# A change to a kernel

A Trainium2 kernel in Tile. Each change is traced through the code before it is run; then its result is given, and at the end why.

## The inputs

From the reference program:

~~~python
D_MODEL = 1024
BATCH = 1
SEQ = 512
DEPTH = 1
RET_HEADS = 4
RET_DK = 128
RET_DV = 256
RET_CHUNK = 128
ROPE_BASE = 10000.0
MOBA_HEADS = 8
MOBA_DH = 64
MOBA_BLOCK = 256
MOBA_TOPK = 3
MOBA_QBLOCK = 64
FFN_HIDDEN = ((8 * D_MODEL + 3 * 256 - 1) // (3 * 256)) * 256
RET_QK = RET_HEADS * RET_DK
RET_V = RET_HEADS * RET_DV
MOBA_W = MOBA_HEADS * MOBA_DH
IN_SPLITS = (RET_QK, RET_QK, RET_V, RET_V, MOBA_W, MOBA_W, MOBA_W, D_MODEL, D_MODEL)
IN_COLS = sum(IN_SPLITS)
RMS_EPS = 1e-6
GN_EPS = 1e-5
NEG = -1e30
kernel_name = "hybrid_retention_moba_block"
_drawn_inputs = setup_inputs
def setup_inputs(seed: int = 0) -> dict:
    key = jax.random.key(seed)
    ks = jax.random.split(key, 12)
    def w(k, shape, fan_in):
        return jax.random.normal(k, shape, jnp.float32) * fan_in ** -0.5
    def gain(k, shape):
        return 1.0 + 0.02 * jax.random.normal(k, shape, jnp.float32)
    return {
        "x": jax.random.normal(ks[0], (BATCH, SEQ, D_MODEL), jnp.float32),
        "norm1_w": gain(ks[1], (DEPTH, D_MODEL)),
        "w_in": w(ks[2], (DEPTH, D_MODEL, IN_COLS), D_MODEL),
        "q_norm_w": gain(ks[3], (DEPTH, MOBA_DH)),
        "k_norm_w": gain(ks[4], (DEPTH, MOBA_DH)),
        "w_ret_out": w(ks[5], (DEPTH, RET_V, D_MODEL), RET_V),
        "w_moba_out": w(ks[6], (DEPTH, MOBA_W, D_MODEL), MOBA_W),
        "w_o": w(ks[7], (DEPTH, D_MODEL, D_MODEL), D_MODEL),
        "norm2_w": gain(ks[8], (DEPTH, D_MODEL)),
        "w_ffn_gate": w(ks[9], (DEPTH, D_MODEL, FFN_HIDDEN), D_MODEL),
        "w_ffn_up": w(ks[10], (DEPTH, D_MODEL, FFN_HIDDEN), D_MODEL),
        "w_ffn_down": w(ks[11], (DEPTH, FFN_HIDDEN, D_MODEL), FFN_HIDDEN),
    }
def setup_inputs(seed=0):
    import zlib
    import numpy as np
    out = dict(_drawn_inputs(seed))
    spreads = {}
    factors = {'norm1_w': 3.57, 'q_norm_w': 8.0, 'k_norm_w': 8.0, 'norm2_w': 4.235}
    for name, (base, spread) in spreads.items():
        noise = np.random.default_rng([zlib.crc32(name.encode()), seed]).standard_normal(out[name].shape)
        drawn = base * np.exp(spread * noise) if base else spread * noise
        out[name] = __import__('jax').numpy.asarray(drawn.astype(out[name].dtype))
    for name, factor in factors.items():
        out[name] = (out[name] * factor).astype(out[name].dtype)
    return out
~~~

## The kernel

This version passes the check below. Parts that the changes do not touch are left out, as marked.

~~~python
from contextlib import ExitStack
import numpy as np
import concourse.bass as bass
import concourse.tile as tile
from concourse import mybir
from concourse._compat import with_exitstack
F32 = mybir.dt.float32
F32R = mybir.dt.float32r
BF = mybir.dt.bfloat16
AF = mybir.ActivationFunctionType
ALU = mybir.AluOpType
AX = mybir.AxisListType
P = 128
S = 512
D = 1024
KT = D // P
NT = S // P
RH = 4
RDK = 128
RDV = 256
MH = 8
MDH = 64
FH = 2816
FT = FH // P
RMS_EPS = 1e-6
GN_EPS = 1e-5
NEG = -1e30
C_RQ, C_RK, C_RV, C_RG, C_MQ, C_MK, C_MV, C_GA, C_GB = np.cumsum(
    [0, 512, 512, 1024, 1024, 512, 512, 512, 1024]).tolist()
PAIRS = 45
SINGLES = 9
AHEAD = (3, 4)
FAHEAD = (4, 6)
STARTERS = 2
EXTRA = 0
ORDER = (("rg", 0), ("rk", 0), ("rv", 0), ("gb", 0), ("rk", 1), ("rv", 1), ("rg", 1), ("gb", 1), ("b", 0), ("b", 1), ("ga", 0), ("a", 0), ("ga", 1), ("a", 1))
WRQ = (0, 0)
RLAG = (1, 2, 3)
SLAG = (1, 1, 1)
ROT = 1
MOT = 0
LATE = 1
RNORM = 4
QKS = 4
RGATE = (2, 0)
SUMS = 2
ATT = (2, 4)
OAHEAD = (4, 6)
SLACK = 1000
MARGIN = 0
HLAG = 1
LLAG = 1
CHUNKS = (6, 8, 8)
LEADS = {6: 4, 8: 3}
K_ID, K_ONE, K_NEG, K_TRI, K_GM, K_GN, K_COS, K_SIN = 0, 128, 256, 384, 512, 528, 544, 1056
K_ALL = 1568
V_N1, V_N2, V_Q, V_K = 0, 8, 16, 17
V_ALL = 18
def weight_plan():
    units = []
    def feat(blocks):
        assert len(blocks) % 16 == 0
        for i in range(0, len(blocks), 16):
            units.append(("F", blocks[i:i + 16]))
    def group(name, col, kts):
        return [(name, k * P, col) for k in range(kts)]
    def wino(name1, col1, name2, col2):
        quarters = ((name1, col1, 0), (name2, col2, 0), (name2, col2, 4), (name1, col1, 4))
        units.append(("W", [(n, (k0 + k) * P, c + i * P) for n, c, k0 in quarters for i in (0, 1) for k in range(4)]))
    units += [("M", (C_MQ, 0)), ("M", (C_MQ, 4)), ("M", (C_MK, 0)), ("M", (C_MK, 4)), ("X", C_MV)]
    for name, i in ORDER:
        if name == "rg":
            units.append(("X", C_RG + 512 * i))
        elif name == "rv":
            units.append(("X", C_RV + 512 * i))
        elif name == "rk" and WRQ[i]:
            wino("w_in", C_RQ + 256 * i, "w_in", C_RK + 256 * i)
        elif name == "rk":
            feat(sum([group("w_in", c + (2 * i + h) * P, KT) for h in (0, 1) for c in (C_RQ, C_RK)], []))
        elif name == "a":
            feat(sum([group("w_ret_out", (4 * i + ct) * P, KT) for ct in range(4)], []))
        elif name == "b":
            feat(sum([group("w_moba_out", (4 * i + ct) * P, 4) for ct in range(4)], []))
        else:
            c = {"ga": C_GA, "gb": C_GB}[name] + 512 * i
            wino("w_in", c + 256, "w_in", c)
    feat(sum([group("w_o", ct * P, KT) for ct in range(KT)], []))
    for c in range(len(CHUNKS)):
        for f in chunk_tiles(c)[::2]:
            wino("w_ffn_gate", f * P, "w_ffn_up", f * P)
        feat([("w_ffn_down", f * P, ct * P) for ct, f in down_order(c) if ct is not None])
    return units
def chunk_tiles(c):
    return range(sum(CHUNKS[:c]), sum(CHUNKS[:c + 1]))
def down_order(c):
    fs = list(chunk_tiles(c))
    lead = LEADS[len(fs)]
    order = [(0, f) for f in fs[:-2]] + [(None, None)]
    order += [(ct, f) for ct in range(1, lead) for f in fs[:-2]]
    order += [(ct, f) for ct in range(lead) for f in fs[-2:]]
    return order + [(ct, f) for ct in range(lead, KT) for f in fs]
WP = ("B11", "T1", "T2", "B21", "B22", "T3", "T4")
WLOAD = {"B11": (0,), "T1": (1, 0), "B22": (2,), "B21": (3,), "T3": (2, 1)}
WSUM = {"T2": ("B22", "T1"), "T4": ("B21", "T2")}
WUSES = {"B11": 1, "T1": 2, "B22": 2, "B21": 2, "T3": 1, "T2": 2, "T4": 1}
@with_exitstack
def hybrid_block(ctx: ExitStack, tc: tile.TileContext, wall, xin, cin, out):
    nc = tc.nc
    plan = weight_plan()
    NU = len(plan)
    cp = ctx.enter_context(tc.tile_pool(name="consts", bufs=1))
    sp = ctx.enter_context(tc.tile_pool(name="acts", bufs=SINGLES))
    bp = ctx.enter_context(tc.tile_pool(name="pairs", bufs=PAIRS))
    tp = ctx.enter_context(tc.tile_pool(name="small", bufs=2))
    dp = ctx.enter_context(tc.tile_pool(name="spill", bufs=1, space=bass.MemoryType.DRAM))
    pp = ctx.enter_context(tc.tile_pool(name="psum", bufs=8, space=bass.MemoryType.PSUM))
    ctx.enter_context(tc.manual_schedule())
    def act(name, dt=F32):
        return sp.tile([P, 512], dt, name=name, tag="a")
    def big(name, dt=F32):
        return bp.tile([P, 1024], dt, name=name, tag="b")
    def halves(name, dt=F32):
        t = big(name, dt)
        return t[:, :512], t[:, 512:]
    def small(name, n, bufs=2):
        return tp.tile([P, n], F32, name=name, tag=name, bufs=bufs)
    uid = [0]
    def nm(s):
        uid[0] += 1
        return f"{s}_{uid[0]}"
    def main_ps():
        return pp.tile([P, 512], F32, name=nm("pm"), tag="bank")
    def side_ps():
        return pp.tile([P, 512], F32, name=nm("ps"), tag="bank")
    A = nc.scalar
    load = {"pe": 0.0, "dve": 0.0}
    class Paced:
        def __init__(self, engine, cost):
            self.engine, self.cost = engine, cost
        def __getattr__(self, name):
            f = getattr(self.engine, name)
            def call(out, *args, **kw):
                self.cost(max(x.free_size() for x in (out, *args) if hasattr(x, "free_size")))
                return f(out, *args, **kw)
            return call
    def dve_cost(n):
        load["dve"] += 70 + 1.08 * n
    def pe_cost(n):
        load["pe"] += max(n, 128) * 0.42
    V, T = Paced(nc.vector, dve_cost), Paced(nc.tensor, pe_cost)
    class Piece:
        def __init__(self, high, low, hlag, llag):
            self.high, self.low, self.h, self.l = high, low, None, None
            self.hlag, self.llag, self.age = hlag, hlag + llag, 0
            self.due()
        def due(self):
            if self.h is None and self.age >= self.hlag:
                self.h = self.high()
            if self.l is None and self.age >= self.llag:
                self.l = self.low(self.h)
            return self.l is not None
        def step(self):
            self.age += 1
            return self.due()
        def finish(self):
            while not self.step():
                pass
        def __getitem__(self, idx):
            self.finish()
            return self.h[idx], self.l[idx]
    later_q = []
    def later(n, f):
        later_q.append([n, f])
    def later_step():
        for e in later_q:
            e[0] -= 1
        while any(e[0] <= 0 for e in later_q):
            e = next(e for e in later_q if e[0] <= 0)
            later_q.remove(e)
            e[1]()
    raw, uses = {}, {}
    pieces = {}
    porder, loads = [], []
    chunk = 0
    for u, (kind, _) in enumerate(plan):
        w = kind in "WX"
        loads += [(u, q, tuple(chunk + x for x in c)) for q, c in
                  (WLOAD.items() if w else ((i, (i,)) for i in range(2)))]
        chunk += 4 if w else 2
        if u >= STARTERS:
            porder += [(u, q) for q in (WP if w else range(2))]
    wstate = {"next": 0, "live": 0, "cap": AHEAD, "load": 0}
    wwait = []
    def load_w(parts=1):
        if wstate["load"] >= len(loads):
            return []
        u, q, cs = loads[wstate["load"]]
        wstate["load"] += 1
        t = raw[u, q] = big(f"raw{u}_{q}")
        uses[u, q] = WUSES.get(q, 1)
        n = 1024 // parts
        def part(i):
            s = slice(i * n, (i + 1) * n)
            nc.sync.dma_start(t[:, s], wall[cs[0], :, s])
            for c in cs[1:]:
                nc.gpsimd.dma_start(t[:, s], wall[c, :, s], accum_op=ALU.add)
        return [lambda i=i: part(i) for i in range(parts)]
    def used(r):
        uses[r] -= 1
        if not uses[r]:
            del raw[r]
            if r[1] not in WSUM:
                for f in load_w():
                    f()
    def piece_emit():
        u, q = r = porder[wstate["next"]]
        wstate["next"] += 1
        wstate["live"] += 1
        if q in WSUM:
            a, b = ((u, x) for x in WSUM[q])
            raw[r] = big(f"wt{u}_{q}")
            uses[r] = WUSES[q]
            V.tensor_tensor(raw[r], raw[a], raw[b], ALU.add)
            used(a)
            used(b)
        src = raw[r]
        def high():
            h = big(f"wh{u}_{q}", F32R)
            A.copy(h, src)
            return h
        def low(h):
            l = big(f"wl{u}_{q}", F32R)
            V.tensor_tensor(l, src, h.bitcast(F32), ALU.subtract)
            used(r)
            return l
        p = Piece(high, low, HLAG if q in WSUM else 0, LLAG)
        pieces[u, q] = p
        wwait.append(p)
    def ready(u, q):
        return all((u, x) in raw for x in WSUM.get(q, (q,)))
    def advance(n):
        later_step()
        for p in list(wwait):
            if p.step():
                wwait.remove(p)
        load["dve"] = max(load["dve"], load["pe"] - SLACK)
        for _ in range(n):
            if wstate["next"] < len(porder) and ready(*porder[wstate["next"]]) and (
                    wstate["live"] < wstate["cap"][0] or (
                    wstate["live"] < wstate["cap"][1] and load["dve"] < load["pe"] - MARGIN)):
                piece_emit()
    def piece(u, q):
        while (u, q) not in pieces:
            for p in list(wwait):
                if p.step():
                    wwait.remove(p)
            if ready(*porder[wstate["next"]]):
                piece_emit()
        return pieces[u, q]
    def piece_done(u, q):
        wstate["live"] -= 1
        del pieces[u, q]
    def blk(u, i, n=1):
        q, j = divmod(i, 8)
        return piece(u, q)[:, j * P:(j + n) * P]
    def mm3(ps, st, mv, start, stop, skip=False):
        (sh, sl), (mh, ml) = st, mv
        T.matmul(ps, lhsT=sh, rhs=mh, start=start, stop=False, skip_group_check=skip)
        T.matmul(ps, lhsT=sh, rhs=ml, start=False, stop=False, skip_group_check=skip)
        T.matmul(ps, lhsT=sl, rhs=mh, start=False, stop=stop, skip_group_check=skip)
    waiting = []
    def settle():
        for p in list(waiting):
            if p.step():
                waiting.remove(p)
    def split(name, src, scale=None, lag=0):
        lows = []
        def high():
            h, l = halves(name, F32R)
            lows.append(l)
            if scale is None:
                A.copy(h, src)
            else:
                A.activation(h, src, AF.Copy, scale=scale)
            return h
        def low(h):
            l = lows[0]
            if scale is None:
                V.tensor_tensor(l, src, h.bitcast(F32), ALU.subtract)
            else:
                V.scalar_tensor_tensor(l, src, scale, h.bitcast(F32), ALU.mult, ALU.subtract)
            return l
        p = Piece(high, low, lag, SLAG[2])
        waiting.append(p)
        return p
    def rsqrt(name, v, n, bufs=2):
        s = small(name + "_s", n)
        y = small(name + "_y", n, bufs)
        t = small(name + "_t", n)
        A.activation(s, v, AF.Sqrt)
        V.reciprocal(y, s)
        V.tensor_tensor(t, y, y, ALU.mult)
        V.tensor_tensor(t, t, v, ALU.mult)
        V.tensor_scalar(t, t, -0.5, 1.5, ALU.mult, ALU.add)
        V.tensor_tensor(y, y, t, ALU.mult)
        return y
    warm = cp.tile([P, 1], F32, name="warm")
    V.memset(warm, 1.0)
    A.activation(warm, warm, AF.Sqrt)
    vec = cp.tile([P, V_ALL], F32, name="vec")
    cst = cp.tile([P, K_COS], F32, name="cst")
    xv, xt, first = big("xv"), {}, []
    xt[0] = xv[:, V_ALL:V_ALL + S]
    for k in range(0, KT, 2):
        xt[k + 1], xt[k + 2] = halves(f"x{k}")
        first += load_w(2)
    nc.sync.dma_start(xv[:, :V_ALL + S], xin[:, :V_ALL + S])
    first[0]()
# ... lines 319 to 322 left out
    nc.sync.dma_start(cst[:, K_TRI:], cin[:, K_TRI:K_COS])
    cs = big("cs")
    nc.sync.dma_start(cs, cin[:, K_COS:K_ALL])
    cosT, sinT = cs[:, :512], cs[:, 512:]
# ... lines 327 to 329 left out
    def two(x):
        return x.rearrange("p (u c) -> p u c", u=2)
    class Wino:
        def __init__(self, name):
            self.name, self.m, self.src = name, {}, {}
        def put(self, m, k, src, scale=None):
            if k % 2 == 0:
                self.m[m, k // 2] = halves(f"{self.name}{m}{k}", F32R)
            h, l = (x[:, (k % 2) * 256:(k % 2) * 256 + 256] for x in self.m[m, k // 2])
            if scale is None:
                A.copy(h, src)
            else:
                src, x = src
                A.activation(h, x, AF.Copy, scale=scale)
            return lambda: V.tensor_tensor(l, src, h.bitcast(F32), ALU.subtract)
        def add(self, k, f):
            lo, hi = slice(0, 256), slice(256, 512)
            if k < 4:
# ... lines 348 to 350 left out
                a = self.put("S3", k, s[:, lo])
                b = self.put("A11", k, f[:, lo])
                a()
                b()
            else:
                k -= 4
                g = self.src.pop(k)
                s, s4 = act(nm("ws")), act(nm("ws"))
                V.tensor_tensor(s[:, lo], f[:, hi], g[:, hi], ALU.subtract)
                a = self.put("S1", k, s[:, lo])
                V.scalar_tensor_tensor(s[:, hi], s[:, lo], -1.0, g[:, lo], ALU.mult, ALU.subtract)
                b = self.put("S2", k, s[:, hi])
                a()
                V.scalar_tensor_tensor(s4[:, lo], s[:, hi], -1.0, f[:, lo], ALU.mult, ALU.subtract)
                a = self.put("A12", k, f[:, lo])
                b()
                b = self.put("S4", k, s4[:, lo])
                a()
                a = self.put("A22", k, f[:, hi])
                b()
                a()
        def sums(self, f):
            lo, hi = ([x[:, :, c:c + 256] for x in f] for c in (0, 256))
            s = {}
            def step(m, j, a, b):
                def go():
                    t = s[m, j] = act(nm("ws"))
                    if isinstance(a, str):
                        V.scalar_tensor_tensor(two(t), two(s[a, j]), -1.0, b, ALU.mult, ALU.subtract)
                    else:
                        V.tensor_tensor(two(t), a, b, ALU.subtract)
                    h, l = self.m[m, j] = halves(f"{self.name}{m}{j}", F32R)
                    A.copy(h, t)
                    return lambda: V.tensor_tensor(l, t, h.bitcast(F32), ALU.subtract)
                return go
            todo = [step("S1", j, hi[j + 2], hi[j]) for j in (0, 1)]
            todo += [step("S2", j, "S1", lo[j]) for j in (0, 1)]
            todo += [step("S4", j, "S2", lo[j + 2]) for j in (0, 1)]
            todo += [step("S3", j, lo[j], hi[j]) for j in (0, 1)]
            return todo
        def __call__(self, m, k):
            c = slice((k % 2) * 256, (k % 2) * 256 + 256)
            return tuple(x[:, c] for x in self.m[m, k // 2])
    hW, mw, hf = Wino("h"), {}, {}
    acc1 = act("acc1")
    for k in range(KT):
        if k % 2 == 0:
            hf[k // 2] = big(f"hf{k}")
        f = two(hf[k // 2])[:, k % 2]
        n1 = xv[:, V_N1 + k:V_N1 + k + 1]
        V.tensor_scalar(f, xt[k], n1, None, ALU.mult)
        c = slice(k % 2 * 512, k % 2 * 512 + 512)
        if k % 2 == 0:
            wh, wl = big(f"mh{k}", F32R), big(f"ml{k}", F32R)
        w = raw[k // 4, k // 2 % 2][:, c]
        m = ("A11", "A21") if k < 4 else ("A12", "A22")
        lows = [hW.put(m[0], k % 4, (f[:, :256], xt[k][:, :256]), n1)]
        A.copy(wh[:, c], w)
# ... lines 409 to 413 left out
        if k % 2 == 1:
            used((k // 4, k // 2 % 2))
        if k == 0:
            A.activation(acc1, xt[k], AF.Square)
        else:
            sq = act(nm("sq"))
            A.activation(sq, xt[k], AF.Square)
            V.tensor_tensor(acc1, acc1, sq, ALU.add)
    V.tensor_copy(vec, xv[:, :V_ALL])
    sums = hW.sums([two(hf[j]) for j in range(4)])
    identb = cp.tile([P, P], BF, name="identb")
    negb = cp.tile([P, P], BF, name="negb")
    def row_factor(name, accs):
        ps = side_ps()
        for t in range(NT):
            for i, a in enumerate(accs):
                T.matmul(ps[:, 2 * t:2 * t + 2], lhsT=a[:, t * P:(t + 1) * P], rhs=ones[:, 0:2],
                         start=i == 0, stop=i == len(accs) - 1)
        v = small(name + "_v", NT)
        V.tensor_scalar(v, ps[:, 0:2 * NT].rearrange("p (t c) -> p t c", c=2)[:, :, 0], 1.0 / D, RMS_EPS,
                        ALU.mult, ALU.add)
        return rsqrt(name, v, NT, 1)
    def row_bcast(name, r, then=None):
        dg = []
        def diag():
            for t in range(NT):
                d = tp.tile([P, P], F32, name=nm("dg"), tag="dg", bufs=4)
                V.tensor_scalar(d, ident, st[r][:, t:t + 1], None, ALU.mult)
                dg.append(d)
        def spread():
            ps = side_ps()
            for t in range(NT):
                T.matmul(ps[:, t * P:(t + 1) * P], lhsT=ones, rhs=dg[t], start=True, stop=True)
            st[name] = act(name)
            A.copy(st[name], ps)
            if then:
                then()
# ... lines 451 to 453 left out
    def run_bg(n):
        for _ in range(n):
            if bg:
                f = bg.pop(0)
                if f:
                    f()
            settle()
    cur = [0]
    def tok_double(mov, evac):
        pss = [main_ps() for _ in range(NT)]
        lows = []
        for k in range(KT):
            for t in range(NT):
                m = ("A11", "A21", "A12", "A22")[k // 4 * 2 + t // 2]
                mm3(pss[t], tuple(x[:, t % 2 * P:t % 2 * P + P] for x in hW(m, k % 4)), mov(k), k == 0, k == KT - 1)
            advance(1)
            for l in lows:
                l()
            lows = [sums.pop(0)() for _ in range(SUMS) if sums and k < KT - 1 and cur[0]]
            run_bg(1)
        for t in range(NT):
# ... lines 475 to 477 left out
    def feat_blocks(blocks, nbg=1):
        pos = 0
        banks = {}
        for b in blocks:
# ... lines 482 to 485 left out
            if first:
                banks[g] = main_ps()
            u = cur[0] + pos // 16
            mv = moving()
            if isinstance(mv, list):
                for i, m in enumerate(mv):
                    mm3(banks[g][:, i * 256:(i + 1) * 256], blk(u, pos % 16), m, first and i == 0, last, True)
            else:
                mm3(banks[g], blk(u, pos % 16), mv, first, last)
            pos += 1
            if pos % 4 == 0:
                if pos % 8 == 0:
                    piece_done(u, (pos - 1) % 16 // 8)
                advance(1)
            elif pos % 2 == 0:
                later_step()
            if last:
                evac(banks.pop(g))
            if pos % 4 == 0:
                run_bg(nbg)
        assert pos % 16 == 0
        cur[0] += pos // 16
    def feat_section(groups, nbg=1):
        feat_blocks([(i, lambda k=k, m=m: m(k), k == 0, k == n - 1, e)
                     for i, (n, m, e) in enumerate(groups) for k in range(n)], nbg)
    wpend = []
    def wino_finish():
        if wpend:
            wpend.pop()()
    def wino_prod(w, u, bank, m, q, start, stop, out):
        pc = piece(u, q)
        tok = plan[u][0] == "X"
        for i in (0, 1):
            for k in range(4):
                if tok:
                    st, mv = tuple(x[:, i * P:(i + 1) * P] for x in w(m, k)), pc[:, k * 256:(k + 1) * 256]
                else:
                    st, mv = pc[:, (4 * i + k) * P:(4 * i + k + 1) * P], w(m, k)
                mm3(bank[:, i * 256:(i + 1) * 256], st, mv, start and i == k == 0, stop and k == 3, True)
            if i == 1:
                piece_done(u, q)
            advance(1)
            if i == 1:
                later(1, lambda: out(bank))
            run_bg(1)
    def wino_begin(w, u, ev):
        X = main_ps()
        wino_prod(w, u, X, "A11", "B11", True, False, ev.p1)
        return X
    def wino_unit(w, ev, X=None):
        u = cur[0]
        cur[0] += 1
        X = X or wino_begin(w, u, ev)
        Y = main_ps()
        wino_prod(w, u, Y, "S1", "T1", True, False, ev.p5)
        wino_finish()
        wino_prod(w, u, X, "S2", "T2", False, False, ev.u2)
        Z = main_ps()
        wino_prod(w, u, Z, "A12", "B21", True, True, ev.c11)
        wino_prod(w, u, Y, "S4", "B22", False, True, ev.c12)
        wino_prod(w, u, X, "S3", "T3", False, False, ev.c22)
        wpend.append(lambda: wino_prod(w, u, X, "A22", "T4", False, True, ev.c21))
    class Quarters:
        def __init__(self, out):
            self.out, self.a, self.b = out, big(nm("qa")), big(nm("qb"))
        def p1(self, x):
            A.copy(self.a[:, :512], x)
        def p5(self, y):
            A.activation(self.a[:, 512:], y, AF.Copy, scale=-1.0)
        def u2(self, x):
            A.activation(self.b[:, :512], x, AF.Copy, scale=-1.0)
        def c11(self, z):
            a = self.a[:, :512]
            V.tensor_tensor(a, z, a, ALU.add)
            later(1, lambda: self.out(0, 0, a))
        def c12(self, y):
            b = self.b[:, :512]
            V.tensor_tensor(b, b, y, ALU.subtract)
            later(1, lambda: self.out(0, 1, b))
        def c22(self, x):
            self.free, b = self.a[:, 512:], self.b[:, 512:]
            V.tensor_tensor(b, self.free, x, ALU.subtract)
            later(1, lambda: self.out(1, 1, b))
        def c21(self, x):
            self.out(1, 0, x)
    mqT, mkT = {}, {}
    r1 = {}
    ss = cp.tile([P, 2, NT, MH], F32, name="ss")
    qraw, kraw = {}, {}
    def qk_evac(i, tiles):
        def f(t, ps):
            if t % 2 == 0:
                tiles[t], tiles[t + 1] = halves(nm("qk"))
            sq = act(nm("sqh"))
            A.copy(tiles[t], ps)
            A.activation(sq, ps, AF.Square)
            V.tensor_reduce(ss[:, i, t, :], sq.rearrange("p (h d) -> p h d", d=MDH), AX.X, ALU.add)
        return f
    def qk_scales():
        n = 2 * NT * MH
        v = small("ssv", n, 1)
        v4 = v.rearrange("p (a t h) -> p a t h", a=2, t=NT)
        V.tensor_tensor(v4, ss, st["r1sq"].unsqueeze(1).unsqueeze(3).to_broadcast([P, 2, NT, MH]), ALU.mult)
        V.tensor_scalar(v, v, 1.0 / MDH, RMS_EPS, ALU.mult, ALU.add)
        y = rsqrt("ssr", v, n, 1)
        y4 = y.rearrange("p (a t h) -> p a t h", a=2, t=NT)
        V.tensor_tensor(y4, y4, st["r1"].unsqueeze(1).unsqueeze(3).to_broadcast([P, 2, NT, MH]), ALU.mult)
        V.tensor_scalar(st["qs"], y[:, :NT * MH], MDH ** -0.5, None, ALU.mult)
        st["ks"] = y4[:, 1]
    def k_norm(t):
        rw = kraw[t].rearrange("p (h d) -> p h d", d=MDH)
        V.tensor_tensor(rw, rw, st["ks"][:, t, :].unsqueeze(2).to_broadcast([P, MH, MDH]), ALU.mult)
    def q_transpose(g):
        ps = side_ps()
        for t in range(NT):
            T.transpose(ps[:, t * P:(t + 1) * P], qraw[t][:, g * P:(g + 1) * P], ident)
        mqT[g] = split(f"mq{g}", ps, None, SLAG[0])
    def split_heads(name, src, scale, lag):
        H, L = big(name + "h", F32R), big(name + "l", F32R)
        own = [(slice(r * MDH, (r + 1) * MDH), slice(r * 512, (r + 1) * 512)) for r in (0, 1)]
        for x in (H, L):
            for p, c in own:
                nc.gpsimd.memset(x[p, 512 - c.start:1024 - c.start].bitcast(F32), 0.0)
        def high():
            for p, c in own:
                A.activation(H[p, c], src[p], AF.Copy, scale=scale[p])
            return H
        def low(h):
            for p, c in own:
                V.scalar_tensor_tensor(L[p, c], src[p], scale[p], H[p, c].bitcast(F32), ALU.mult, ALU.subtract)
            return L
        p = Piece(high, low, lag, SLAG[2])
        waiting.append(p)
        return p
    def k_transpose(g):
        ps = side_ps()
        for t in range(NT):
            T.transpose(ps[:, t * P:(t + 1) * P], kraw[t][:, g * P:(g + 1) * P], ident)
        mkT[g] = split_heads(f"mk{g}", ps, st["wqk"], SLAG[0])
    st["qs"] = cp.tile([P, NT * MH], F32, name="qs")
    def norm1_rows():
        V.tensor_copy(identb, ident)
        V.tensor_copy(negb, cst[:, K_NEG:K_NEG + P])
        st["r1"] = row_factor("r1", [acc1])
        st["r1sq"] = small("r1sq", NT, 1)
        V.tensor_tensor(st["r1sq"], st["r1"], st["r1"], ALU.mult)
        st["wqk"] = small("wqk", 1, 1)
        V.tensor_tensor(st["wqk"], vec[:, V_Q:V_Q + 1], vec[:, V_K:V_K + 1], ALU.mult)
# ... lines 634 to 638 left out
    def k_pieces(k):
        u, q = cur[0] + k // 4, k % 4 // 2
        x = piece(u, q)[:, k % 2 * 512:k % 2 * 512 + 512]
        if k % 2 == 1:
            piece_done(u, q)
        return x
    held = {}
    def k_mov(k):
        if k not in held:
            held[k] = k_pieces(k)
        return held[k]
# ... lines 650 to 657 left out
    def mv_out(pair, u, x):
        for i in (0, 1):
            t = 2 * pair + i
            if i == 0 and t not in mv:
                mv[t], mv[t + 1] = halves(f"mv{t}")
            A.activation(mv[t][:, u * 256:(u + 1) * 256], x[:, i * 256:(i + 1) * 256], AF.Copy,
                         scale=st["r1"][:, t:t + 1])
        if (pair, u) == (1, 0):
# ... lines 666 to 669 left out
            if MOT:
                bg.extend(mo_steps)
    for _ in range(EXTRA):
        for f in load_w():
            f()
    wino_unit(hW, Quarters(mv_out))
    mo, srg_ev = {}, {}
    items = [(2 * g + r, i) for g in range(MH // 2) for i in range(NT) for r in (0, 1)]
    att, both = {}, {}
    def score_products(h, i):
        hp, r = h // 2, h % 2
        W, d = (i + 1) * P, slice(i * P, (i + 1) * P)
        ps = side_ps()
        if i < 2:
            kh, kl = (two(x)[:, :, :W] for x in mkT[hp][:, :])
            o = ps[:, :2 * W].rearrange("p (u c) -> p u c", u=2)
            mm3(o, mqT[hp][:, d], (kh, kl), True, False)
            T.matmul(o[:, :, d], lhsT=identb, rhs=negb.unsqueeze(1).to_broadcast([P, 2, P]), start=False, stop=True)
            for x in (0, 1):
                both[2 * hp + x, i] = ps[:, x * W:(x + 1) * W]
        else:
            mm3(ps[:, :W], mqT[hp][:, d], mkT[hp][:, r * 512:r * 512 + W], True, False)
            T.matmul(ps[:, d], lhsT=identb, rhs=negb, start=False, stop=True)
            both[h, i] = ps[:, :W]
    def att_scores(h, i):
        if (h, i) not in both:
            score_products(h, i)
        W, ps = (i + 1) * P, both.pop((h, i))
        mx, nb = small("mx", 1, 4), small("nb", 1, 4)
        V.tensor_reduce(mx, ps[:, :W], AX.X, ALU.max)
        q = st["qs"][:, i * MH + h:i * MH + h + 1]
        V.tensor_scalar(nb, mx, -1.0, q, ALU.mult, ALU.mult)
        p = act(nm("p"))
        l = small("l", 1, 6)
        A.activation(p[:, :W], ps[:, :W], AF.Exp, bias=nb, scale=q, accum_out=l)
        att[h, i] = (p, l)
    def att_transpose(h, i):
        p, l = att[h, i]
        W = (i + 1) * P
        ps = side_ps()
        for j in range(i + 1):
            T.transpose(ps[:, j * P:(j + 1) * P], p[:, j * P:(j + 1) * P], ident)
        pt = act(nm("pt"))
        A.copy(pt[:, :W], ps[:, :W])
        rl = small("rl", 1, 6)
        V.reciprocal(rl, l)
        att[h, i] = (pt, rl)
    def att_values(h, i):
        pt, rl = att.pop((h, i))
        ps = side_ps()
        for j in range(i + 1):
            T.matmul(ps[:, :MDH], lhsT=pt[:, j * P:(j + 1) * P], rhs=mv[j][:, h * MDH:(h + 1) * MDH],
                     start=j == 0, stop=j == i)
        V.tensor_scalar(mo[i][:, h * MDH:(h + 1) * MDH], ps[:, :MDH], rl, None, ALU.mult)
    def att_step(n):
        if 0 <= n - ATT[1] < len(items):
            att_values(*items[n - ATT[1]])
        if 0 <= n - ATT[0] < len(items):
            att_transpose(*items[n - ATT[0]])
        if n < len(items):
            att_scores(*items[n])
    moT = {}
    def mo_transpose(f):
        ps = side_ps()
        for t in range(NT):
            T.transpose(ps[:, t * P:(t + 1) * P], mo[t][:, f * P:(f + 1) * P], ident)
        moT[f] = split(f"moT{f}", ps, None, SLAG[0])
    srg = {}
    def rg_unit(n):
        def out(pair, i, x):
            if (pair, i) == (1, 0):
                A.copy(ev.free, x)
                x = ev.free
            srg[2 * n + i, pair] = x
            if (pair, i) == (1, 0):
                gates(n)
                ret_done("rg")
        ev = Quarters(out)
        wino_unit(hW, ev)
    ready_gates = []
    def gates(n):
        ready_gates.append(n)
        for m in (0, 1):
            if ready_gates.count(m) == 2:
                ready_gates[:] = [x for x in ready_gates if x != m]
                bg.extend([None] * RGATE[m] + [lambda h=2 * m + i, p=p: ret_gate(h, p) for i in (0, 1) for p in (0, 1)])
    due = ["rg", "rg", "rv", "rv"]
    def ret_done(name):
        due.remove(name)
        if not due:
            later(1, ret_finish)
    rT = {}
    class Two:
        def __init__(self, h, l):
            self.h, self.l = h, l
        def __getitem__(self, idx):
            return self.h[idx], self.l[idx]
    def rot_out(h0):
        def f(r, c, x):
            a, b = halves(nm("rot"))
            hf = RDK // 2
            if h0 is None:
                c, h = c
                V.tensor_tensor(a, x, cosT, ALU.mult)
                V.tensor_tensor(b[:hf], x[hf:], sinT[hf:], ALU.mult)
                V.tensor_tensor(b[hf:], x[:hf], sinT[:hf], ALU.mult)
                V.tensor_tensor(a, a, b, ALU.add)
                (rqT, rkT)[c][h] = split(f"r{c}_{h}", a, None, SLAG[1])
                return
            cos, sin = (y[:, r * 256:(r + 1) * 256].unsqueeze(1).to_broadcast([P, 2, 256]) for y in (cosT, sinT))
            V.tensor_tensor(two(a), two(x), cos, ALU.mult)
            V.tensor_tensor(two(b)[:hf], two(x)[hf:], sin[hf:], ALU.mult)
            V.tensor_tensor(two(b)[hf:], two(x)[:hf], sin[:hf], ALU.mult)
            V.tensor_tensor(a, a, b, ALU.add)
            if (c, h0) not in rT:
                H, L = big(f"rH{c}_{h0}", F32R), big(f"rL{c}_{h0}", F32R)
                rT[c, h0] = H, L
                for i in (0, 1):
                    s = slice(i * 512, (i + 1) * 512)
                    (rqT, rkT)[c][h0 + i] = Two(H[:, s], L[:, s])
            H, L = (two(y)[:, :, r * 256:(r + 1) * 256] for y in rT[c, h0])
            later(ROT, lambda: A.copy(H, two(a)))
            later(ROT + 1, lambda: V.tensor_tensor(L, two(a), H.bitcast(F32), ALU.subtract))
        return f
    rqT, rkT = {}, {}
    rv = {}
    def rv_out(h0):
        def f(pair, i, x):
            rv[h0 + i, pair] = split(f"rv{h0 + i}_{pair}", x, None, 0 if (pair, i) == (1, 0) else SLAG[1])
            if (pair, i) == (1, 0):
                a, b = ([lambda h=h, j=j: ret_scores(h, j) for j in range(NT)] for h in (h0, h0 + 1))
                v, w = ([lambda h=h, p=p: ret_values(h, p) for p in range(2)] for h in (h0, h0 + 1))
                if h0 and not MOT:
                    bg.extend(mo_steps)
                bg.extend(a + b[:2] + [None, None] + v + b[2:] + [None] * 4 + w + [None])
                gates(h0 // 2)
                ret_done("rv")
        return f
# ... lines 808 to 818 left out
    mvs = cp.tile([P, RH * NT, 2], F32, name="mvs")
    sc_off = {0: ("a", 0), 1: ("b", 0), 2: ("c", 0), 3: ("b", 384)}
    def ret_scores(h, j):
        n0 = min(j * P, 256)
        w = S - n0
        ps = side_ps()
        mm3(ps[:, :w], rkT[h][:, j * P:(j + 1) * P], rqT[h][:, n0:], True, True)
        key, off = sc_off[j]
        if off == 0:
            sc[h, key] = halves(nm("sc"), F32R)
        H, L = sc[h, key]
        d0 = j * P - n0
        s = sk[:, h * NT + j:h * NT + j + 1]
        tmp = tp.tile([P, P], F32, name=nm("dia"), tag="dg", bufs=4)
        rest = S - (j + 1) * P
        o, d = slice(off + P, off + P + rest), slice(off, off + P)
        def first():
            V.scalar_tensor_tensor(tmp, ps[:, d0:d0 + P], s, tri, ALU.mult, ALU.mult)
            if rest:
                A.activation(H[:, o], ps[:, d0 + P:w], AF.Copy, scale=s)
        def second():
            A.copy(H[:, d], tmp)
            if rest:
                V.scalar_tensor_tensor(L[:, o], ps[:, d0 + P:w], s, H[:, o].bitcast(F32), ALU.mult, ALU.subtract)
        later(RLAG[0], first)
        later(RLAG[1], second)
        later(RLAG[2], lambda: V.tensor_tensor(L[:, d], tmp, H[:, d].bitcast(F32), ALU.subtract))
    def ret_values(h, pair):
        ps = side_ps()
# ... lines 848 to 854 left out
        def stats():
            for i in (0, 1):
                bs = tp.tile([P, 6], F32, name=nm("bs"), tag="bs", bufs=4)
                V.bn_stats(bs, ps[:, i * 256:(i + 1) * 256])
                V.bn_aggr(mvs[:, h * NT + 2 * pair + i, :], bs)
            if pair == 0:
                ro[h, 0], ro[h, 1] = halves(f"ro{h}")
            A.copy(ro[h, pair], ps)
        later(1, stats)
    def ret_stats():
        v = small("gnv", RH * NT, 1)
        V.tensor_tensor(v, mvs[:, :, 1], gq2, ALU.mult)
        V.tensor_scalar(v, v, GN_EPS, None, ALU.add)
        y = rsqrt("gn", v, RH * NT, 1)
        V.tensor_tensor(y, y, gq, ALU.mult)
        st["gn"] = y
        st["gb"] = b = small("gb", RH * NT, 1)
        V.scalar_tensor_tensor(b, mvs[:, :, 0], -1.0, y, ALU.mult, ALU.mult)
    def ret_gate(h, pair):
# ... lines 874 to 879 left out
        def gate():
            for i in (0, 1):
                t = 2 * pair + i
                c = slice(i * 256, (i + 1) * 256)
                V.scalar_tensor_tensor(x[:, c], x[:, c], st["r1"][:, t:t + 1], sg[:, c], ALU.mult, ALU.mult)
        later(1, gate)
    def ret_norm(h, pair):
        o = ro[h, pair]
        for i in (0, 1):
            c = slice(i * 256, (i + 1) * 256)
            x = h * NT + 2 * pair + i
            A.activation(o[:, c], o[:, c], AF.Identity, scale=st["gn"][:, x:x + 1], bias=st["gb"][:, x:x + 1])
        later(1, lambda: V.tensor_tensor(o, o, srg[h, pair], ALU.mult))
    retT = {}
    def ret_transpose(f):
        h, half = divmod(f, 2)
        ps = side_ps()
        for t in range(NT):
            c = (t % 2) * 256 + half * P
            T.transpose(ps[:, t * P:(t + 1) * P], ro[h, t // 2][:, c:c + P], ident)
        retT[f] = split(f"ret{f}", ps, None, SLAG[0])
    def ret_finish():
        bg.append(ret_stats)
        bg.append(None)
        order = [(h, x) for h in range(RH) for x in range(2)]
        for n in range(len(order) + RNORM):
            if n < len(order):
                bg.append(lambda n=n: ret_norm(*order[n]))
            if n >= RNORM:
                bg.append(lambda f=n - RNORM: ret_transpose(f))
    def hmov(k):
        m = ("A11", "A21") if k < 4 else ("A12", "A22")
        return [hW(x, k % 4) for x in m]
    def rk_unit(n):
        h = 2 * n
        if WRQ[n]:
            wino_unit(hW, Quarters(rot_out(h)))
        else:
            blocks = [((c, x), lambda k=k: hmov(k), k == 0, k == KT - 1,
                       lambda ps, c=c, x=x: later(1, lambda: rot_out(None)(0, (c, x), ps)))
                      for x in (h, h + 1) for c in (0, 1) for k in range(KT)]
            feat_blocks(blocks[:KT] + [wino_finish] + blocks[KT:])
    def rv_unit(n):
        wino_unit(hW, Quarters(rv_out(2 * n)))
    sga, sgb, mixT = {}, {}, {}
    def tokens(row, i):
        return row[:, i * 256:(i + 1) * 256].unsqueeze(1).to_broadcast([P, 2, 256])
    def gate_out(dst, ct0):
        tiles = {}
        def f(r, c, x):
            if c not in tiles:
                tiles[c] = big(nm("g"))
                ct = ct0 + 2 * (1 - c)
                for i in (0, 1):
                    dst[ct + i] = tiles[c][:, i * 512:(i + 1) * 512]
            g = two(tiles[c])[:, :, r * 256:(r + 1) * 256]
            V.tensor_tensor(g, two(x), tokens(st["r1b"], r), ALU.mult)
            later(1, lambda: A.activation(g, g, AF.Sigmoid))
        return f
    def b_evac(ct):
        def f(ps):
            V.tensor_tensor(sgb[ct], ps, sgb[ct], ALU.mult)
        return f
    def a_evac(ct):
        def f(ps):
            m = sga.pop(ct)
            V.tensor_tensor(m, ps, m, ALU.mult)
            V.tensor_tensor(m, m, sgb.pop(ct), ALU.add)
            mixT[ct] = split(f"mix{ct}", m, None, SLAG[1])
        return f
    def branch(cts, n, mov, evac):
        blocks = [(ct, lambda k=k: mov[k][:, :], k == 0, k == n - 1, evac(ct)) for ct in cts for k in range(n)]
        feat_blocks(blocks[:n] + [wino_finish] + blocks[n:])
    make = {
        "rg": rg_unit, "rk": rk_unit, "rv": rv_unit,
        "ga": lambda n: wino_unit(hW, Quarters(gate_out(sga, 4 * n))),
        "gb": lambda n: wino_unit(hW, Quarters(gate_out(sgb, 4 * n))),
        "a": lambda n: branch(range(4 * n, 4 * n + 4), KT, retT, a_evac),
        "b": lambda n: branch(range(4 * n, 4 * n + 4), 4, moT, b_evac),
    }
    for name, n in ORDER:
        make[name](n)
    assert not bg
    x2 = {}
    x2d = dp.tile([P, KT, S], F32, name="x2d")
    acc2, hfs = [], {}
    h2 = Wino("h2")
    for k in range(KT):
        if k % 2 == 0:
            x2[k], x2[k + 1] = halves(f"xr{k}")
        nc.gpsimd.dma_start(x2[k], xin[:, V_ALL + k * S:V_ALL + (k + 1) * S])
    def o_evac(ct):
        def f(ps):
            V.tensor_tensor(x2[ct], ps, x2[ct], ALU.add)
            if ct % 2 == 0:
                hfs[ct], hfs[ct + 1] = halves(f"h2f{ct}")
            hf = hfs.pop(ct)
            V.tensor_scalar(hf, x2[ct], vec[:, V_N2 + ct:V_N2 + ct + 1], None, ALU.mult)
            h2.add(ct, hf)
            sq = act(nm("sq"))
            A.activation(sq, x2[ct], AF.Square)
            if 0 < ct < KT - LATE:
                nc.gpsimd.dma_start(acc2[0], sq, accum_op=ALU.add)
            else:
                acc2.append(sq)
            nc.sync.dma_start(x2d[:, ct, :], x2.pop(ct))
        return f
    wstate["cap"] = OAHEAD
    feat_section([(KT, lambda k: mixT[k][:, :], o_evac(ct)) for ct in range(KT)])
    gT = {}
    def norm2_a():
        st["r2"] = row_factor("r2", acc2)
    unscaled = []
    def scaled(f):
        if "r2b" in st:
            f()
        else:
            unscaled.append(f)
    def scale_now():
        for f in unscaled:
            f()
    class Hidden:
        def __init__(self, f):
            self.f = f
            self.a, self.b = big(nm("fa")), big(nm("fb"))
        def p1(self, x):
            A.copy(self.a[:, :512], x)
        def p5(self, y):
            A.activation(self.a[:, 512:], y, AF.Copy, scale=-1.0)
        def u2(self, x):
            A.activation(self.b[:, :512], x, AF.Copy, scale=-1.0)
        def c11(self, z):
            a = self.a[:, :512]
            V.tensor_tensor(a, z, a, ALU.add)
            scaled(self.gate)
        def gate(self):
            a = self.a[:, :512]
            V.tensor_tensor(two(a), two(a), tokens(st["r2b"], 0), ALU.mult)
            later(1, lambda: A.activation(a, a, AF.Silu))
        def c12(self, y):
            b = self.b[:, :512]
            V.tensor_tensor(b, b, y, ALU.subtract)
        def c22(self, x):
            V.tensor_tensor(self.b[:, 512:], self.a[:, 512:], x, ALU.subtract)
        def c21(self, x):
            scaled(lambda: self.gate2(x))
        def gate2(self, x):
            a = self.a[:, 512:]
            V.tensor_tensor(two(a), two(x), tokens(st["r2b"], 1), ALU.mult)
            later(1, lambda: A.activation(a, a, AF.Silu))
            if self.f in chunk_tiles(len(CHUNKS) - 1):
                b = self.b.rearrange("p (h u c) -> p h u c", h=2, u=2)
                V.tensor_tensor(b, b, two(st["r2b"]).unsqueeze(2).to_broadcast([P, 2, 2, 256]), ALU.mult)
            later(2, lambda: V.tensor_tensor(self.b, self.b, self.a, ALU.mult))
            later(3, self.done)
        def done(self):
            h, l = big(f"gh{self.f}", F32R), big(f"gl{self.f}", F32R)
            src = self.b.rearrange("p (h u c) -> p u h c", h=2, u=2)
            hv, lv = (x.rearrange("p (u h c) -> p u h c", h=2, u=2) for x in (h, l))
            A.copy(hv, src)
            for i in (0, 1):
                gT[self.f + i] = tuple(x[:, i * 512:(i + 1) * 512] for x in (h, l))
            later(1, lambda: V.tensor_tensor(lv, src, hv.bitcast(F32), ALU.subtract))
    def hidden(f):
        while f not in gT:
            later_step()
        return gT[f]
    acc = {}
    def down(c, ct):
        def e(ps):
# ... lines 1050 to 1055 left out
            if c < len(CHUNKS) - 1:
                V.tensor_tensor(a, ps, a, ALU.add)
            if c == len(CHUNKS) - 2:
                V.tensor_tensor(a, a, st["r2b"], ALU.mult)
                nc.gpsimd.dma_start(a, x2d[:, ct, :], accum_op=ALU.add)
            if c == len(CHUNKS) - 1:
                o = act(nm("o"))
                n = 1 if ct < KT - 1 else 2
                for t in (slice(i * S // n, (i + 1) * S // n) for i in range(n)):
                    V.tensor_tensor(o[:, t], ps[:, t], a[:, t], ALU.add)
                    nc.sync.dma_start(out[:, ct, t], o[:, t])
        return e
    wstate["cap"] = FAHEAD
    bg += [None] * 4 + [norm2_a, None, None] + row_bcast("r2b", "r2", scale_now)
    for c in range(len(CHUNKS)):
        for f in chunk_tiles(c)[::2]:
            wino_unit(h2, Hidden(f))
        fs = list(chunk_tiles(c))
        feat_blocks([wino_finish if ct is None else
                     (ct, lambda f=f: hidden(f), f == fs[0], f == fs[-1], down(c, ct))
                     for ct, f in down_order(c)])
# ... lines 1077 to 1096 left out
def kernel(**inputs):
# ... lines 1098 to 1103 left out
    for kind, what in plan:
# ... lines 1105 to 1108 left out
        elif kind == "X":
            rows += [w["w_in"][r * P:(r + 4) * P, c:c + 256].reshape(4, P, 256).transpose(1, 0, 2)
                     for r, c in ((0, what), (0, what + 256), (4, what + 256), (4, what))]
        else:
            rows += [np.concatenate([w[name][r:r + P, c:c + P] for name, r, c in what[i:i + 8]], axis=1)
                     for i in range(0, len(what), 8)]
    wall = np.stack([r.reshape(P, 1024) for r in rows])
    x = np.asarray(inputs["x"])[0]
    xin = np.empty((P, V_ALL + KT * S), np.float32)
# ... lines 1118 to 1120 left out
    xin[:, V_Q] = np.tile(np.asarray(inputs["q_norm_w"])[0], 2)
    xin[:, V_K] = np.tile(np.asarray(inputs["k_norm_w"])[0], 2)
    arrays = {"wall": wall, "xin": xin, "cin": _consts()}
    nc = bacc.Bacc("TRN2", target_bir_lowering=False, num_devices=1)
    args = [nc.dram_tensor(n, a.shape, F32, kind="ExternalInput").ap() for n, a in arrays.items()]
    args.append(nc.dram_tensor("out", (P, KT, S), F32, kind="ExternalOutput").ap())
# ... lines 1127 to 1132 left out
~~~

## The check

Each version is built for the chip and then run in the instruction-level simulator with its race detector on. The run must end, and the outputs must be finite and agree with the reference within bounds. A version can fail by a data race, a semaphore race, a deadlock, NaN or inf, wrong values, a read of memory that it has not written, or a refusal by the build. The simulator fills memory that was never written with NaN and refuses most reads of bytes that still belong to an earlier tile. Tile gives a tile its slot at its first write; tiles of one tag take their slots in the order in which the code first writes them, while other ready work may be reordered; a deadlock over slots is found when the kernel is built.

## Change 1, to the kernel above

~~~diff
--- before.py
+++ after.py
@@ -32,7 +32,7 @@
 AHEAD = (3, 4)
 FAHEAD = (4, 6)
 STARTERS = 2
-EXTRA = 0
+EXTRA = 2
 ORDER = (("rg", 0), ("rk", 0), ("rv", 0), ("gb", 0), ("rk", 1), ("rv", 1), ("rg", 1), ("gb", 1), ("b", 0), ("b", 1), ("ga", 0), ("a", 0), ("ga", 1), ("a", 1))
 WRQ = (0, 0)
 RLAG = (1, 2, 3)
@@ -48,7 +48,6 @@
 OAHEAD = (4, 6)
 SLACK = 1000
 MARGIN = 0
-HLAG = 1
 LLAG = 1
 CHUNKS = (6, 8, 8)
 LEADS = {6: 4, 8: 3}
@@ -99,10 +98,9 @@
     order += [(ct, f) for ct in range(1, lead) for f in fs[:-2]]
     order += [(ct, f) for ct in range(lead) for f in fs[-2:]]
     return order + [(ct, f) for ct in range(lead, KT) for f in fs]
-WP = ("B11", "T1", "T2", "B21", "B22", "T3", "T4")
-WLOAD = {"B11": (0,), "T1": (1, 0), "B22": (2,), "B21": (3,), "T3": (2, 1)}
-WSUM = {"T2": ("B22", "T1"), "T4": ("B21", "T2")}
-WUSES = {"B11": 1, "T1": 2, "B22": 2, "B21": 2, "T3": 1, "T2": 2, "T4": 1}
+WP = ("T1", "B11", "B22", "T2", "B21", "T3", "T4")
+WLOAD = {"T1": (1, 0), "B11": (0,), "B22": (2,), "B21": (3,), "T3": (2, 1)}
+WNEXT = {"T1": ("T2", 2), "T2": ("T4", 3)}
 @with_exitstack
 def hybrid_block(ctx: ExitStack, tc: tile.TileContext, wall, xin, cin, out):
     nc = tc.nc
@@ -178,12 +176,13 @@
             e = next(e for e in later_q if e[0] <= 0)
             later_q.remove(e)
             e[1]()
-    raw, uses = {}, {}
+    raw, chunk_of = {}, {}
     pieces = {}
     porder, loads = [], []
     chunk = 0
     for u, (kind, _) in enumerate(plan):
         w = kind in "WX"
+        chunk_of[u] = chunk
         loads += [(u, q, tuple(chunk + x for x in c)) for q, c in
                   (WLOAD.items() if w else ((i, (i,)) for i in range(2)))]
         chunk += 4 if w else 2
@@ -197,7 +196,6 @@
         u, q, cs = loads[wstate["load"]]
         wstate["load"] += 1
         t = raw[u, q] = big(f"raw{u}_{q}")
-        uses[u, q] = WUSES.get(q, 1)
         n = 1024 // parts
         def part(i):
             s = slice(i * n, (i + 1) * n)
@@ -206,23 +204,19 @@
                 nc.gpsimd.dma_start(t[:, s], wall[c, :, s], accum_op=ALU.add)
         return [lambda i=i: part(i) for i in range(parts)]
     def used(r):
-        uses[r] -= 1
-        if not uses[r]:
-            del raw[r]
-            if r[1] not in WSUM:
-                for f in load_w():
-                    f()
+        t = raw.pop(r)
+        u, q = r
+        if q in WNEXT:
+            q, c = WNEXT[q]
+            nc.gpsimd.dma_start(t, wall[chunk_of[u] + c], accum_op=ALU.add)
+            raw[u, q] = t
+            return
+        for f in load_w():
+            f()
     def piece_emit():
         u, q = r = porder[wstate["next"]]
         wstate["next"] += 1
         wstate["live"] += 1
-        if q in WSUM:
-            a, b = ((u, x) for x in WSUM[q])
-            raw[r] = big(f"wt{u}_{q}")
-            uses[r] = WUSES[q]
-            V.tensor_tensor(raw[r], raw[a], raw[b], ALU.add)
-            used(a)
-            used(b)
         src = raw[r]
         def high():
             h = big(f"wh{u}_{q}", F32R)
@@ -233,11 +227,11 @@
             V.tensor_tensor(l, src, h.bitcast(F32), ALU.subtract)
             used(r)
             return l
-        p = Piece(high, low, HLAG if q in WSUM else 0, LLAG)
+        p = Piece(high, low, 0, LLAG)
         pieces[u, q] = p
         wwait.append(p)
     def ready(u, q):
-        return all((u, x) in raw for x in WSUM.get(q, (q,)))
+        return (u, q) in raw
     def advance(n):
         later_step()
         for p in list(wwait):
@@ -528,21 +522,21 @@
             if i == 1:
                 later(1, lambda: out(bank))
             run_bg(1)
-    def wino_begin(w, u, ev):
-        X = main_ps()
-        wino_prod(w, u, X, "A11", "B11", True, False, ev.p1)
-        return X
-    def wino_unit(w, ev, X=None):
+    def wino_unit(w, ev):
         u = cur[0]
         cur[0] += 1
-        X = X or wino_begin(w, u, ev)
         Y = main_ps()
         wino_prod(w, u, Y, "S1", "T1", True, False, ev.p5)
         wino_finish()
-        wino_prod(w, u, X, "S2", "T2", False, False, ev.u2)
+        X = main_ps()
+        wino_prod(w, u, X, "A11", "B11", True, False, ev.p1)
+        wino_prod(w, u, Y, "S4", "B22", False, True, lambda y: None)
+        def both(x):
+            ev.u2(x)
+            later(1, lambda: ev.c12(Y))
+        wino_prod(w, u, X, "S2", "T2", False, False, both)
         Z = main_ps()
         wino_prod(w, u, Z, "A12", "B21", True, True, ev.c11)
-        wino_prod(w, u, Y, "S4", "B22", False, True, ev.c12)
         wino_prod(w, u, X, "S3", "T3", False, False, ev.c22)
         wpend.append(lambda: wino_prod(w, u, X, "A22", "T4", False, True, ev.c21))
     class Quarters:
~~~

### Trace

1. Hunks in order.
- `EXTRA = 2`: two more raw loads (tag "b", 45 slots of 4096 bytes per partition) before the first `wino_unit`.
- `HLAG` removed.
- `WP`, `WLOAD` reordered; `WSUM`, `WUSES` replaced by `WNEXT`.
- `chunk_of` added; `uses` removed.
- `used`: pops raw, then accumulates another wall chunk into the same tile, or loads the next one.
- `piece_emit`: no `wt` tile and no vector add; `ready` becomes a membership test.
- `wino_unit`: T1 into Y, the previous T4, B11 into X, B22 into Y, T2 into X with `both`, B21 into Z, T3, T4 deferred.

2. Are the weight sums the same? Chunks are 0 = B11, 1 = B12, 2 = B22, 3 = B21, both in `kernel`'s "X" rows and in `wino`'s `quarters`. Previously T1 = c1+c0, T2 = B22+T1, T4 = B21+T2. Now `"T1": ("T2", 2)` adds `wall[chunk_of[u] + 2]` onto T1, and `"T2": ("T4", 3)` adds chunk 3. `chunk_of[u] = chunk` is set before `chunk += 4`, so for u = 4 after four two-chunk units it is 8, giving chunks 10 and 11. T3 = c2+c1 is unchanged. The sums match in fp32.

3. Is the in-place accumulate legal and ordered? `nc.gpsimd.dma_start(t, wall[...], accum_op=ALU.add)` is fp32 DRAM to SBUF, [128,1024] on both sides. The Trainium skill's page on DMA ties accumulate to the GpSimd queue, which this is. It also warns that any other access of the same bytes must wait on the accumulate's semaphore. Accesses to `t` are: sync load, first accumulate, `A.copy(h, src)`, `V.tensor_tensor(l, src, ...)`, second accumulate, then the next piece's copy. All name one tile, so Tile's RAW/WAR/WAW tracking puts a wait at each link that has a write; the subtract follows the copy because it reads `h`. `used(r)` runs after the subtract is emitted, so the old piece reads T1 before the add in program order.

4. Who writes `raw[u,"T2"]` before its first read? `used` sets `raw[u, q] = t` after issuing the DMA, and `ready` demands the name. With `Piece(high, low, 0, LLAG)`, the high copy is emitted at once and the low one step later. T2's copy therefore waits on the DMA, which waits on T1's subtract, which waits on T1's copy: all earlier instructions. No cycle arises from this chain.

5. Can `piece` spin for ever? It stops only if `porder[next]` never becomes ready. Per W unit, `used` of T1 and T2 loads nothing; B11, B22, B21, T3 and T4 each load once: five loads for five entries of `WLOAD`. The window stays constant. With only four raws (T1, B11, B22, B21): T1 becomes T2 in place, B11 brings T3, B22 brings the next T1, B21 the next B11, T3 the next B22, T4 the next B21. Every piece has its raw in time, and two extra loads only deepen this. `porder` T1, B11, B22, T2, B21, T3, T4 is the order of the `wino_prod` calls, with T4(u) consumed just after T1(u+1); the loop emits T4(u) before T1(u+1). For T2, the loop steps `wwait`, which emits T1's low and so publishes T2. In F units q is 0 or 1, never in `WNEXT`, so a load follows. On the last units `load_w` returns `[]`.

6. Evacuations against accumulation. T1 into Y: `later(1, p5)` fires at the first `advance` of the next product (the previous T4, or B11 where `wpend` is empty, as in the first unit), before B22 touches Y. B11 into X: p1 fires after the first half of B22, before T2 touches X. Both snapshots are taken before the next accumulation. The T2 product calls `both` at B21's first `advance`: `u2` reads X before T3 writes it. X's last product is still T4.

7. Start flags: `start and i == k == 0` is true for T1 on Y, B11 on X and B21 on Z. The PSUM page says the first such matmul clears the whole bank's bits, so the i = 1 half overwrites, and B22, T2, T3, T4 accumulate. `stop` remains on B22, B21 and T4.

8. Does `c12` see a written b and a complete Y? `u2` writes `b[:, :512]`, then `later(1, lambda: ev.c12(Y))` runs one step later. Y's final product B22 was finished before T2. `lambda y: None` merely drops the earlier callback. Y closes over this call's local variable, so the deferred call keeps the right bank.

9. A consequence: order of `out`. At B21's second `advance`, c12 runs and queues out(0,1); c11 is queued after it. At T3's first `advance`, out(0,1) runs, then c11, and out(0,0) runs one step later. The first two outputs swap. `mv_out` allocates on `t not in mv`; its printed lines accept u = 1 first. `rv_out` and `rg_unit` key on (pair, i) and act specially only on (1,0). `gate_out` makes `tiles[c]` when absent. `Hidden.c12` touches b only; `gate` touches a. (1,0) still comes last, through `wpend`, after c22 sets `self.free`. The swap is harmless in every printed consumer.

10. PSUM banks: formerly X(u), X(u+1), Y(u+1) coexisted at `wino_finish`; now X(u) and Y(u+1) do, then X(u+1) joins. Later X, Y and Z coexist until c12 and c11, as before. No growth against eight banks.

11. Tag "b" slots. Old raw tiles: four plain ones, plus T2 and briefly T4 when the add writes T4 while T2 is still read: five mostly, six at its peak in Winograd units. New: four plus EXTRA two, with T2 and T4 in place: a steady six. Winograd peaks do not rise, but during F units (rk, a, b, w_o, down) raw goes from four to six. Standing there: `hW` up to 16 tiles or `h2` 14, pieces two tiles each, heads or `gT`. In a down section a rough sum is 14 + 8 (gT) + 4 (`acc`) + 6 raw + 8 to 12 for pieces + a few Hidden tiles, close to 45. Earlier sections depend on left-out allocation lines. The total cannot be formed, so an overrun leading to a slot deadlock stays possible but unshown.

12. GpSimd queue order: accumulates now also wait on vector subtracts, and later accumulates wait behind them. Each waits for earlier-emitted work; the `split_heads` memsets are first writes of tag "b" tiles, so they also wait for a free slot. Names: `HLAG`, `uses`, `wino_begin` have no remaining printed use. SBUF bytes do not grow, since pool sizes are unchanged.

13. Weighing: values, snapshots, readiness and ordering all close. The riskiest new access is the in-place accumulate onto T1, closed by `src` being the same tile in copy, subtract and DMA, with `used(r)` after the subtract. The only open risk is two more "b" tiles in F units, which would show as a deadlock at build. The forecast is a pass.

Verdict before the run: it passes the check (chance of passing: 69 in 100).

### Result

The version deadlocked.

~~~text
DeadlockException: Deadlock detected!
Tile sc_304_3529 (needed by I-3546, InstActivation from kernel.py::832) is waiting for a slot of tag 'b' of pool 'pairs' (bufs=45); all of that tag's slots are held by g_247_2601, g_249_2631, hA110_113, hA112_138, hA120_165, hA122_192, hA220_168, hA222_195, hS10_375, hS11_379, hS20_421, hS21_425, hS30_486, hS31_490, hS40_454, hS41_458, moT0_3335, moT1_3357, moT2_3383, moT3_3405, qa_283_3242, qa_54_871, qb_284_3243, qb_55_872, r0_3_2990, r1_3_3042, raw14_B21_3327, raw14_B22_3260, raw14_T1_3183, raw14_T3_3374, raw15_0_3421, raw15_1_3523, ro0_2639, ro1_2910, rv2_0_3240, rv2_1_3323, rv3_0_3223, rv [cut]
If the tiles on a line above must be live at the same time, raise bufs= for their tag or give some of them another tag.
  line 1121, in kernel: with tile.TileContext(nc) as tc:
~~~

## Trying a fix

Step 11 named this slot risk: `EXTRA = 2` widens the raw window. The message shows six raw tiles (raw14_T1, raw14_B21, raw14_B22, raw14_T3, raw15_0, raw15_1) among the 45 holders while sc_304_3529 waits. Step 5 shows that four suffice, so the two extra loads must go.

~~~diff
--- before.py
+++ after.py
@@ -33,5 +33,5 @@
 FAHEAD = (4, 6)
 STARTERS = 2
-EXTRA = 2
+EXTRA = 0
 ORDER = (("rg", 0), ("rk", 0), ("rv", 0), ("gb", 0), ("rk", 1), ("rv", 1), ("rg", 1), ("gb", 1), ("b", 0), ("b", 1), ("ga", 0), ("a", 0), ("ga", 1), ("a", 1))
 WRQ = (0, 0)
~~~

Every release still brings one load or changes its tile in place, so raw tiles fall from six to four; the passing kernel also needed a slot for its summed tiles. The chain T1, T2, T4 and the new product order stay. Four raws feed every piece. The risk left is that reordered products lengthen some other tag "b" lifetime, or a fault the early deadlock hid. Both seem small, so a pass is likely. Chance of passing: 87 in 100.

The patched version passed the check.

The run confirms that dropping the two extra loads cures the fault; the in-place sums and the new product order stay. It gives up the deeper prefetch. "the two extra loads must go" claims too much, since no printed line rules out one. Nor does "Every release still brings one load" hold at the end, where `load_w` returns `[]`. Other lifetimes were not tested alone, and the patched version was not run on a chip.

## Why change 1 failed

Tiles of one tag share its `bufs` slots, each taken at the first write in code order; that is Tile's rule, as the check states it. Before the change the raw window was four tiles, and a fifth or sixth slot was taken only while a summed tile lived. The two extra loads made six the steady count until the loads ran out, because `used` replaces each tile or keeps it.

On a chip. The build stops while the instructions are being ordered, so no program exists and nothing reaches a chip.

The trace in hindsight. Step 11 looked at the right tag but left the overrun "possible but unshown". It said "Winograd peaks do not rise" and looked for the pressure in down sections. Yet its own counts were "five mostly" before and "a steady six" after, and a permanent six is growth in Winograd units as well.

The tight section was never added up. The raws named belong to units 14 and 15, which `ORDER` makes `("gb", 1)` and `("b", 0)`, and they are loaded ahead of use. The newest Quarters pair listed was made before the last rv output of unit 12, which comes out inside the next unit, so the unit being worked is likely 13, `("rg", 1)`. There the queue `bg` runs `ret_scores` for heads 2 and 3, while `moT`, `ro`, `rv`, gates and Quarters tiles are live. Most of those allocations are printed.

Step 5's "two extra loads only deepen this" tested only whether each raw arrives, not what the deeper window costs. Step 13 called two more "b" tiles in F units "The only open risk", although the stall likely came in a Winograd unit, and forecast a pass.

To carry over. When a change deepens a prefetch window in a tag shared with working tiles, add up the live tiles in the section where most background work overlaps, and compare the steady count, not only the old peak, with `bufs`.
